# A change to a kernel

A Trainium2 kernel in raw Bass. Each change is traced through the code before it is run; then its result is given, and at the end why.

## The inputs

From the reference program:

~~~python
D_MODEL = 1024
BATCH = 1
SEQ = 512
DEPTH = 1
MIX_WIDTH = D_MODEL
CONV_WIDTH = MIX_WIDTH // 2
CONV_GROUPS = 8
CONV_K = 3
HGRN_WIDTH = MIX_WIDTH - CONV_WIDTH
HGRN_HEAD_DIM = 128
HGRN_HEADS = HGRN_WIDTH // HGRN_HEAD_DIM
CHUNK = 64
IN_COLS = 3 * CONV_WIDTH + 4 * HGRN_WIDTH
N_MEM = 256
MEM_HEADS = 4
MEM_HEAD_DIM = D_MODEL // MEM_HEADS
PEER_HEADS = 8
PEER_N_KEYS = 128
PEER_N_EXPERTS = PEER_N_KEYS * PEER_N_KEYS
PEER_DK = 128
PEER_TOPK = 16
PEER_BLOCK = 128
EPS = 1e-6
kernel_name = "hymba_conv_hgrn2_memxattn_peer"
_drawn_inputs = setup_inputs
def setup_inputs(seed: int = 0) -> dict:
    key = jax.random.key(seed)
    ks = jax.random.split(key, 24)
    f32 = jnp.float32
    L, D = DEPTH, D_MODEL
    def nrm(k, shape, scale):
        return jax.random.normal(k, shape, f32) * scale
    def gain(k, shape):
        return 1.0 + 0.02 * jax.random.normal(k, shape, f32)
    return {
        "x": jax.random.normal(ks[0], (BATCH, SEQ, D), f32),
        "mem": jax.random.normal(ks[1], (BATCH, N_MEM, D), f32),
        "mix_norm_w": gain(ks[2], (L, D)),
        "w_in": nrm(ks[3], (L, D, IN_COLS), D ** -0.5),
        "conv_w": nrm(ks[4], (L, CONV_K, CONV_WIDTH), CONV_K ** -0.5),
        "conv_norm_w": gain(ks[5], (L, CONV_WIDTH)),
        "hgrn_lb_logits": 0.1 * jax.random.normal(ks[6], (L + 1, HGRN_WIDTH), f32),
        "hgrn_norm_w": gain(ks[7], (L, HGRN_WIDTH)),
        "w_out": nrm(ks[8], (L, MIX_WIDTH, D), MIX_WIDTH ** -0.5),
        "xattn_norm_w": gain(ks[9], (L, D)),
        "mem_norm_w": gain(ks[10], (L, D)),
        "wq_mem": nrm(ks[11], (L, D, D), D ** -0.5),
        "wkv_mem": nrm(ks[12], (L, D, 2 * D), D ** -0.5),
        "wo_mem": nrm(ks[13], (L, D, D), D ** -0.5),
        "ffn_norm_w": gain(ks[14], (L, D)),
        "peer_w_query": nrm(ks[15], (L, D, PEER_HEADS * 2 * PEER_DK), D ** -0.5),
        "peer_sub_keys": nrm(ks[16], (L, PEER_HEADS, 2, PEER_N_KEYS, PEER_DK), PEER_DK ** -0.5),
        "peer_down": nrm(ks[17], (L, PEER_N_EXPERTS, D), D ** -0.5),
        "peer_up": nrm(ks[18], (L, PEER_N_EXPERTS, D), 0.5),
        "final_norm_w": gain(ks[19], (D,)),
    }
def setup_inputs(seed=0):
    import zlib
    import numpy as np
    out = dict(_drawn_inputs(seed))
    spreads = {}
    factors = {'hgrn_lb_logits': 4.178,
     'hgrn_norm_w': 3.102,
     'xattn_norm_w': 6.272,
     'mem_norm_w': 5.1,
     'final_norm_w': 8.062,
     'ffn_norm_w': 7.712}
    for name, (base, spread) in spreads.items():
        noise = np.random.default_rng([zlib.crc32(name.encode()), seed]).standard_normal(out[name].shape)
        drawn = base * np.exp(spread * noise) if base else spread * noise
        out[name] = __import__('jax').numpy.asarray(drawn.astype(out[name].dtype))
    for name, factor in factors.items():
        out[name] = (out[name] * factor).astype(out[name].dtype)
    return out
~~~

## The kernel

This version passes the check below. Parts that the changes do not touch are left out, as marked.

~~~python
from contextlib import ExitStack
import concourse.bass as bass
from concourse import mybir
F32 = mybir.dt.float32
F32R = mybir.dt.float32r
BF16 = mybir.dt.bfloat16
U32 = mybir.dt.uint32
ALU = mybir.AluOpType
ACT = mybir.ActivationFunctionType
AX_X = mybir.AxisListType.X
P = 128
D = 1024
KC = D // P
SEQ = 512
NT = SEQ // P
# ... lines 16 to 25 left out
NK = 128
# ... lines 27 to 29 left out
RING = 4
FRONT = 84
RAW0, RAW = 68, 8
QPOS = RAW0 + RAW
USED = FRONT + RAW
ST = NT - 1
DT = NT - 1
# ... lines 37 to 43 stand in the diff
STEPS = DN // TB
HOTS = 3
PER_GROUP = 6
GROUPS = STEPS // PER_GROUP
DURING = AHEAD + PER_GROUP * GROUPS
DCH = DN // CH
FAR = DCH - 1
GT = 4
# ... lines 52 to 73 stand in the diff
FIRST_GATHER = 0
KEEP = 16
SPILL = NK - KEEP
def row_stream():
    stream, own, edge = [], 0, 0
    for k in range(ROWS):
        if edge < EDGE_SLOTS and k >= FIRST_EDGE:
            stream.append((True, edge))
# ... lines 82 to 90 left out
def build(nc, x_in, mem_in, vecs_in, final_in, ffn_in, front_w, keys_in, down_in, down_rows, up_in, out, gate_dram, hid_dram):
    ctx = ExitStack()
    with ctx:
        def sem(name):
            return ctx.enter_context(nc.semaphore(name))
        KB = 256
        with ExitStack() as over:
# ... lines 98 to 101 left out
            w_low = aliased("w_low", 28, [RING, D], 0)
            w_hi = aliased("w_high", 44, [RING, D], 44)
            hT_half = [aliased("hT_high", 60, [KC, SEQ], 60), aliased("hT_low", 76, [KC, SEQ], 76)]
# ... lines 105 to 120 left out
        kept = ctx.enter_context(nc.sbuf_tensor("kept", [P, 44 * KB], F32))
        under_w = ctx.enter_context(nc.sbuf_tensor("under_w", [P, 16 * KB], F32))
        arena = ctx.enter_context(nc.sbuf_tensor("arena", [P, int(147.5 * KB)], F32))
        psum = ctx.enter_context(nc.psum_tensor("psum", [P, 8, 512], F32))
        def at(kb, n, *dims):
            where, kb = (kept, kb) if kb < 44 else (under_w, kb - 44) if kb < 60 else (arena, kb - 60)
            a = where[:, int(kb * KB):int(kb * KB) + n]
            if len(dims) == 2:
                return a.rearrange("p (a b) -> p a b", a=dims[0])
            if len(dims) == 3:
                return a.rearrange("p (a b c) -> p a b c", a=dims[0], b=dims[1])
            return a
# ... lines 133 to 148 left out
        ring = at(28, RING * D, RING, D)
        hn = at(92, NT * D, NT, D)
# ... lines 151 to 183 left out
                self.hk = at(small + 6, rows * P, rows, P)
        dense_k, sparse_k = TopK(108, 124, 5), TopK(184, 92, 2)
        hk = dense_k.hk
        esum = at(27.75, 16)
# ... lines 188 to 200 stand in the diff
        fin_out = at(60, NT * D, NT, D)
        iota2 = psum[:, 3, 0:P].bitcast(BF16).rearrange("p (j r) -> p j r", r=2)
        gate_ps = psum[:, 3, P:P + 3 * P // 2]
        pieces = gate_ps.bitcast(BF16).rearrange("p (n q r) -> p n q r", q=3, r=2)
# ... lines 205 to 212 left out
        hid_ones = [at(156, 10 * DN, 10, DN), at(133, 3 * DN, 3, DN)] + [at(kb, DN, 1, DN) for kb in (114, 205.5, 138)]
        hid_kept = [at(kb, DN) for kb in [156 + 1.5 * j for j in range(10)] + [133, 134.5, 136, 114, 205.5, 138]]
        uraw = at(76, RING_U * D, RING_U, D)
        wraw = at(108, 4 * DN, 4, DN)
        gates = [at(kb, FAR * GT * CH, FAR, GT * CH) for kb in (116, 45, 50, 55)]
        hidr = at(60, 4 * DN, 4, DN)
        ld_mem, ld_vec, ld_fin, ld_last = (sem(n) for n in ("ld_mem", "ld_vec", "ld_fin", "ld_keys_and_ffn"))
        ld_x = [sem(f"ld_x{t}") for t in range(NT)]
# ... lines 221 to 227 stand in the diff
        ld_c = [sem(f"ld_up_rows{j}") for j in range(RING_C)]
        dot_done, gel3_ready, sparse_added = sem("dot_done"), sem("gel3_ready"), sem("sparse_added")
        up_high, up_low = sem("up_high"), sem("up_low")
        consts = sem("consts")
        class Norm:
            def __init__(self, name, src, dst, hT, tiles, gain, col, banks):
                self.src, self.dst, self.hT, self.tiles, self.gain, self.col, self.banks = src, dst, hT, tiles, gain, col, banks
                self.root, self.h, self.tr, self.high, self.ready = (
                    sem(f"{name}_{s}") for s in ("root", "h", "transposed", "high", "ready"))
# ... lines 237 to 245 left out
        bank_free = sem("bank_free")
        i_out, k_out, v_out = sem("i_out"), sem("k_out"), sem("v_out")
        rows_done = sem("i_and_v_done")
        lb_step = sem("lower_bound_step")
        fg_ready, logf_ready, G_ready, expG_ready, qk_ready = (
            sem(n) for n in ("fg_ready", "logf_ready", "G_ready", "expG_ready", "qk_ready"))
        conv_y, conv_sq, conv_sum, conv_root = (sem(n) for n in ("conv_y", "conv_sq", "conv_sum", "conv_root"))
        ke_tr, ke_out, a_done, a_ready = (sem(n) for n in ("ke_tr", "ke_out", "a_done", "a_ready"))
        u_done, s_ready, o_done, o_sq, o_sum, o_root = (
            sem(n) for n in ("u_done", "s_ready", "o_done", "o_sq", "o_sum", "o_root"))
        product_done, x_added_to = sem("output_product_done"), sem("x_mixed_then_attended")
        MIXED, MIX_PRODUCTS = 2 * NT, NT + 1
        q_out, sc_done, sc_max, sc_exp, p_ready, p_tr, pT_out, ao_done, ao_out = (
            sem(n) for n in ("q_out", "sc_done", "sc_max", "sc_exp", "p_ready", "p_tr", "pT_out", "ao_done", "ao_out"))
        qp_high, kv_high, kv_low = (sem(n) for n in ("q_then_p_high", "k_and_v_high", "k_and_v_low"))
        qp_out, pk_done, pk_out = sem("qp_out"), sem("pk_done"), sem("pk_out")
        KS = 4
        qs_out = sem("qs_out")
        best_ready, e_ready, hk_ready, hk_tr, hkT_out = (
            sem(n) for n in ("best_ready", "e_ready", "hk_ready", "hk_tr", "hkT_out"))
        hot_ready, gate_done, gate_out = (sem(n) for n in ("hot_ready", "gate_done", "gate_out"))
        stored = [sem(f"gates_stored{s}") for s in range(2)]
        ld_up = [sem(f"ld_up{s}") for s in range(RING_U)]
        ld_gate = [sem(f"ld_gate{s}") for s in range(4)]
        ld_hid = [sem(f"ld_hid{s}") for s in range(4)]
        hid_stored = [sem(f"hid_stored{s}") for s in range(2)]
        gelu_out, w_raw, w_high, w_ready, up_done, out_done, x_added = (
            sem(n) for n in ("gelu_out", "w_raw", "w_high", "w_ready", "up_done", "out_done", "x_added"))
        ao_high, y_high, y_ready = sem("ao_high"), sem("y_high"), sem("y_ready")
        fin_root, fin_y, out_stored = (sem(n) for n in ("fin_root", "fin_y", "out_stored"))
        edge_moved, edge_ones = sem("edge_moved"), sem("edge_ones")
        dve_step, act_step, pool_step = sem("dve_step"), sem("act_step"), sem("pool_step")
        class Steps:
            def __init__(self, eng, own):
                self.eng, self.own, self.n = eng, own, 0
            def put(self, ins):
                ins.then_inc(self.own, 1)
                self.n += 1
            def end(self):
                self.eng.wait_ge(self.own, self.n)
# ... lines 286 to 291 stand in the diff
        def kv_part(n):
            if n < 4:
                return [a[:, 2 * n:2 * n + 2, :] for a in (KT_half[0], KT, KT_half[1])]
# ... lines 295 to 297 left out
        def _(sp):
            def load_block(b, s):
                sp.dma_start(ring[:, s, :], front_w[bass.ds(b, 1)].rearrange("b p n -> (b p) n")).then_inc(wt[s], 16)
            def load_down(i, s):
                sp.dma_start(ring[:, s, :], down_in[bass.ds(i, 1)].rearrange("b p n -> (b p) n")).then_inc(wt[s], 16)
# ... lines 303 to 320 left out
            def load_up(i, s):
                sp.dma_start(uraw[:, up_slot(s), :], up_in[bass.ds(i, 1)].rearrange("b p n -> (b p) n")).then_inc(ld_up[s], 16)
            def load_gates(i, s):
                sp.dma_start(gates[s], gate_dram[:, :, bass.ds(i * CH, GT * CH)]).then_inc(ld_gate[s], 16)
            def load_hid(i, s):
                sp.dma_start(hidr[:, s, 0:DE], hid_dram[bass.ds(i, 1)].rearrange("b p n -> (b p) n")).then_inc(ld_hid[s], 16)
# ... lines 327 to 382 left out
        def _(pool):
# ... lines 384 to 398 left out
            def low(b, s):
                pool.wait_ge(high_ready, b + 1)
                nc.gpsimd.tensor_tensor(w_low[:, s, :], ring[:, s, :], w_hi[:, s, :].bitcast(F32),
                                        ALU.subtract).then_inc(low_ready, 1)
            nc.gpsimd.memset(aT, 0.0).then_inc(consts, 1)
            def kv_low_part(n):
                pool.wait_ge(kv_high, n + 1)
                high, raw, lo = kv_part(n)
                nc.gpsimd.tensor_tensor(lo, raw, high.bitcast(F32), ALU.subtract).then_inc(kv_low, 1)
# ... lines 408 to 410 left out
            for b in range(40, 56):
                low(b, b % 4)
                if b < 46:
                    kv_low_part(b - 40)
                elif b >= 54:
                    kv_low_part(b - 54 + 6)
            with pool.Fori(14, FRONT // 4) as r:
# ... lines 418 to 435 stand in the diff
                if i == FIRST_GATHER:
                    pool.wait_ge(idx_ready, 1)
                    while k < 5:
                        down_row(k)
                        k += 1
                if i == FIRST_GATHER + 1:
                    while k < RING_A:
                        if k == 5:
                            pool.wait_ge(pk_done, KS + 4 * DT)
                        down_row(k)
                        k += 1
                while k < DOTS_A and i > FIRST_GATHER and (k - RING_A) * (AHEAD - 8 - FIRST_GATHER) < (i - FIRST_GATHER - 1) * (DOTS_A - RING_A):
                    down_row(k)
                    k += 1
            pool.wait_ge(hk_ready, DT - 1)
            pool.wait_ge(hk_tr, DT - 1)
            while k < DOTS_A + RING_B:
# ... lines 453 to 463 stand in the diff
                if k < RING:
                    pool.wait_ge(block_used, USED + NK - RING + k + 1)
                elif k == RING:
                    pool.wait_ge(block_used, USED + NK)
                if RING <= k < RING_C:
                    pool.wait_ge(up_done, k - RING + 1)
                if RING + 2 <= k < RING_C:
                    pool.wait_ge(w_raw, 2 * (3 if k == RING + 2 else 6))
                if k >= RING_C:
                    pool.wait_ge(sparse_added, k - RING_C + 1)
# ... lines 474 to 479 stand in the diff
            act.sem_inc(bank_free, 4)
            act.sem_inc(gelu_out, 2)
            act.sem_inc(gate_out, 3)
            step = Steps(act, act_step)
            def square(u, t):
                step.end()
                step.put(nc.scalar.activation(junk, u.src[:, t, :], ACT.Square, accum_out=ss[:, u.col + t:u.col + t + 1]))
# ... lines 487 to 491 left out
            def norm_tiles(u, landed, count):
                for t in range(u.tiles):
                    act.wait_ge(landed[t], count[t])
# ... lines 495 to 502 left out
            def high(b, s, landed):
                act.wait_ge(wt[s], landed)
                nc.scalar.activation(w_hi[:, s, :], ring[:, s, :], ACT.Copy).then_inc(high_ready, 1)
            def high_up(i, s, landed):
                act.wait_ge(ld_up[s], landed)
                nc.scalar.activation(up_hi[:, s % 4, :], uraw[:, up_slot(s), :], ACT.Copy).then_inc(up_high, 1)
            def weight_high(i, s):
                act.wait_ge(w_raw, i * 2 + 2)
                nc.scalar.activation(wgt_half[0][:, s, :], wraw[:, s, :], ACT.Copy).then_inc(w_high, 1)
            def ahead(b):
# ... lines 513 to 604 left out
            def kv_high_part(n):
# ... lines 606 to 609 left out
                high, raw, _ = kv_part(n)
# ... lines 611 to 632 left out
            def attention_exp(h):
# ... lines 634 to 636 left out
                for t in range(NT):
                    bank = 2 * ((h + 1) % 2) + t // 2
# ... lines 639 to 684 left out
            def query_out(n):
# ... lines 686 to 688 left out
                j, bank = (n + RAW) % 16, 4 + n % 4
# ... lines 690 to 716 left out
            def early(i, s, landed, used, slot_free, done, first=False):
# ... lines 718 to 723 left out
                nc.scalar.activation(hid[s % 2], psum[:, 4 + s % 2, 0:DE], ACT.Gelu).then_inc(gelu_out, 1)
# ... lines 725 to 727 left out
            def early_at(i):
                early(i, i % 4, 16 * ((USED + i + 2) // 4 + 1), USED + i + 1, 16 * (i // 2) if i > 1 else None, i + 3, i == 0)
            def early_tiles(i0, i1):
                with act.Fori(i0 // 4, i1 // 4) as r:
                    for s in range(4):
                        early(r * 4 + s, s, r * 16 + 16 * ((USED + s + 2) // 4 + 1), r * 4 + (USED + s + 1),
# ... lines 734 to 743 stand in the diff
                    .then_inc(hkT_out, 1)
# ... lines 745 to 762 stand in the diff
                    turned_out(CHOSEN[1])
            for i in range(EXP_AT[-1], AHEAD - 1):
                early_at(i)
            act.wait_ge(hk_tr, 2)
            turned_out(CHOSEN[2])
            early_at(AHEAD - 1)
            def store_gates(c, q):
                rows = P // PIECES
                act.dma_start(gate_dram[:, c, q * rows * CH:(q + 1) * rows * CH],
                              stage[:, c % 2, q * rows:(q + 1) * rows, :].rearrange("p i n -> p (i n)"))\
                    .then_inc(stored[c % 2], 16)
            for n in range(STEPS):
# ... lines 775 to 777 left out
                if n == GEL_AT:
                    act.wait_ge(dot_done, EDGE_DONE)
                    step(nc.scalar.activation(edge_gel, edge_dot, ACT.Gelu))
                if GEL_AT <= n < GEL_AT + PARTS:
                    q = n - GEL_AT
                    act.dma_start(edge_back[E0:P, q * EDGE_SLOTS:(q + 1) * EDGE_SLOTS],
                                  edge_gel[q * EDGE:(q + 1) * EDGE, :]).then_inc(edge_moved, 16)
                if n == LAST_TURN:
                    act.wait_ge(hk_tr, DT)
                    turned_out(CHOSEN[0])
                    early_at(AHEAD + n + 1)
                if k == 0 and c >= 2:
                    act.wait_ge(stored[c % 2], 16 * PIECES * (c // 2))
                for m in (2 * n, 2 * n + 1):
                    act.wait_ge(gate_done, m + 1)
# ... lines 793 to 802 left out
            for j in range(KEEP):
                i = SPILL + j
                if j == 0:
                    act.wait_ge(stored[0], 16 * PIECES * ((FAR + 1) // 2))
# ... lines 807 to 812 left out
                nc.scalar.activation(hid_kept[j][:, 0:DE], psum[:, 4 + i % 2, 0:DE], ACT.Gelu).then_inc(gelu_out, 1)
                if i == NK - 4:
                    act.wait_ge(dot_done, ROWS)
                    high_up(0, 0, 16)
# ... lines 817 to 823 stand in the diff
            for s in range(2, 4):
                high_up(s, s, 16)
                weight_high(s, s)
            for u in range(4, RING_U):
# ... lines 828 to 838 stand in the diff
                    act.wait_ge(sparse_added, SLOTS)
                elif n < NT - 1:
                    act.wait_ge(x_added, 2 * t + 2)
# ... lines 842 to 854 left out
        def _(dve):
            step = Steps(dve, dve_step)
            def norm_rows(u):
# ... lines 858 to 862 left out
                if whole < u.tiles:
                    dve.wait_ge(u.root, 2)
                    for c in (slice(0, D // 2), slice(D // 2, D)) if u is not mixn else (slice(0, D),):
                        for t in range(whole, u.tiles):
                            nc.vector.tensor_scalar(u.dst[:, t, c], u.src[:, t, c], rs[:, u.col + t:u.col + t + 1], None,
                                                    ALU.mult).then_inc(u.h, 1)
            def norm_gain(u):
                for k in range(KC):
                    dve.wait_ge(u.high, k + 1)
                    nc.vector.scalar_tensor_tensor(u.hT[1][:, k, 0:u.tiles * P], psum[:, u.banks[k % 4], 0:u.tiles * P],
                                                   vec[:, u.gain + k:u.gain + k + 1], u.hT[0][:, k, 0:u.tiles * P].bitcast(F32),
                                                   ALU.mult, ALU.subtract).then_inc(u.ready, 1)
# ... lines 875 to 919 left out
            def states(h):
                dve.wait_ge(u_done, h + 1)
                for n in range(NCH - 1):
# ... lines 923 to 925 left out
                    else:
                        ins = nc.vector.scalar_tensor_tensor(S[:, h, n + 1, :], S[:, h, n, :], decay[:, h, n:n + 1], u,
# ... lines 928 to 989 left out
            def attended(h):
                for c in range(2):
                    dve.wait_ge(ao_high, 2 * h + c + 1)
                    nc.vector.tensor_tensor(hT_half[1][:, 2 * h + c, :], psum[:, 6 + c, :],
                                            hT_half[0][:, 2 * h + c, :].bitcast(F32), ALU.subtract).then_inc(ao_out, 1)
            def attention_q_low(b):
                dve.wait_ge(qp_high, b + 1)
                nc.vector.tensor_tensor(qT_half[1][:, b, :], psum[:, QB[b % 4], :], qT_half[0][:, b, :].bitcast(F32),
                                        ALU.subtract).then_inc(q_out, 1)
            def attention_p_low(h):
                for m in range(MT):
                    dve.wait_ge(qp_high, KC + MT * h + m + 1)
                    nc.vector.tensor_tensor(pT_half[1][:, h % 2, m, :], psum[:, 4 + m, :], pT_half[0][:, h % 2, m, :].bitcast(F32),
                                            ALU.subtract).then_inc(pT_out, 1)
# ... lines 1004 to 1019 left out
            for n, t in enumerate(TILES_LAST):
                residual(MIX_PRODUCTS, 1, t, n)
                if n == 1:
                    dve.wait_ge(ffns.root, 1)
                    nc.vector.tensor_scalar(hn[:, ST, :], x[:, ST, :], rs[:, ffns.col:ffns.col + 1], None, ALU.mult)\
                        .then_inc(ffns.h, 1)
            norm_rows(ffnn)
            dve.wait_ge(ffns.high, 1)
            nc.vector.tensor_tensor(hT_half[1][:, :, DN:SEQ], hT_s, hT_half[0][:, :, DN:SEQ].bitcast(F32), ALU.subtract)\
                .then_inc(ffns.high, 1)
# ... lines 1030 to 1040 stand in the diff
                        dve.wait_ge(edge_moved, 16 * PARTS)
                        step(nc.vector.tensor_tensor(h_chunks, edge_h, ffn_row.rearrange("p (k n) -> p k n", k=KC), ALU.mult))
# ... lines 1043 to 1049 stand in the diff
                for values, vals, index in lists:
                    step.put(nc.vector.max(vals[:, 0:8], values))
                k = dots(k, between[0])
                step.end()
                for values, vals, index in lists:
                    step.put(nc.vector.max_index(index[:, 0:8], vals[:, 0:8], values))
                    step.put(nc.vector.match_replace(values, vals[:, 0:8], values, NEG))
# ... lines 1057 to 1130 left out
            nc.vector.scalar_tensor_tensor(idx3.bitcast(U32), sparse_k.hk[:, 0, :], float(NK), sparse_k.hk[:, 1, :],
                                           ALU.mult, ALU.add).then_inc(idx_ready, 1)
# ... lines 1133 to 1137 left out
            dve.wait_ge(pk_out, KS + 4 * DT)
            kd = 0
            def gate_pieces(gate, where, rest):
                step(nc.vector.tensor_scalar(where[:, 0, :].bitcast(U32), gate.bitcast(U32), UPPER, None, ALU.bitwise_and))
                step(nc.vector.tensor_tensor(rest, gate, where[:, 0, :], ALU.subtract))
                step(nc.vector.tensor_scalar(where[:, 1, :].bitcast(U32), rest.bitcast(U32), UPPER, None, ALU.bitwise_and))
                nc.vector.tensor_tensor(where[:, 2, :], rest, where[:, 1, :], ALU.subtract).then_inc(hk_ready, 1)
            for n, t in enumerate(CHOSEN):
                kd = choose(score[:, t, :], dense_k, kd, DOTS_SCORES, DOTS_CAND, DOTS_HOT, hk if n else hk_last, max(n - 1, 0))
                if n:
                    step(gates_of(dense_k, gate_f, n + 2))
                    gate_pieces(gate_f, hk[:, 2:5, :], gate_r)
# ... lines 1150 to 1157 stand in the diff
                    return hkT[:, q, n * PAIRS:(n + 1) * PAIRS, :].rearrange("p n (j r) -> p n j r", j=1).to_broadcast([P, PAIRS, P, 2])
                if n:
                    dve.wait_ge(hot_ready, 2 * n)
                if n % (P // TB) == 0:
                    t = n // (P // TB)
                    step.put(nc.vector.tensor_copy(
# ... lines 1164 to 1171 left out
                nc.vector.tensor_tensor(
                    hot_g[:, s], hot_i.rearrange("p (n q) i r -> p n q i r", q=1).to_broadcast(each),
                    pieces[:, m:m + PAIRS].rearrange("p n q (i r) -> p n q i r", i=1).to_broadcast(each), ALU.mult)\
                    .then_inc(hot_ready, 1)
            for n in range(STEPS):
                if n == 0:
                    dve.wait_ge(hkT_out, 2 * (DT - 1))
                if n == DN // TB - P // TB:
# ... lines 1180 to 1193 stand in the diff
                nc.vector.memset(ones_of[:, :, DE:DN], 1.0).then_inc(edge_ones, 1)
            def low_up(i, s):
                dve.wait_ge(up_high, i + 1)
                nc.vector.tensor_tensor(up_lo[:, up_slot(s), :], uraw[:, up_slot(s), :], up_hi[:, s % 4, :].bitcast(F32),
                                        ALU.subtract).then_inc(up_low, 1)
            def sparse_up(k, s, landed, added):
                dve.wait_ge(ld_c[s], landed)
                if added is not None:
                    dve.wait_ge(sparse_added, added)
                nc.vector.scalar_tensor_tensor(x[:, ST, :], rows_c[s], w3[:, bass.ds(k, 1)], x[:, ST, :],
                                               ALU.mult, ALU.add).then_inc(sparse_added, 1)
            def weigh(i, s, quad, gate_landed, landed, block, kept_hid=None):
                dve.wait_ge(ld_gate[quad], gate_landed)
                if kept_hid is None:
                    dve.wait_ge(ld_hid[s % 4], landed)
                else:
                    dve.wait_ge(gelu_out, landed)
                h = hidr[:, s % 4, :] if kept_hid is None else kept_hid
                nc.vector.tensor_tensor(
                    wraw[:, s % 4, 0:FAR * CH].rearrange("p (c n) -> p c n", n=CH),
                    h[:, 0:FAR * CH].rearrange("p (c n) -> p c n", n=CH),
                    gates[quad][:, :, (s % 4) * CH:(s % 4 + 1) * CH], ALU.mult).then_inc(w_raw, 1)
                nc.vector.tensor_tensor(
                    wraw[:, s % 4, FAR * CH:].rearrange("p (i n) -> p i n", i=1),
                    h[:, FAR * CH:].rearrange("p (i n) -> p i n", i=1),
                    stage[:, FAR % 2, bass.ds(block, 1), :], ALU.mult).then_inc(w_raw, 1)
            def weight_low(i, s):
                dve.wait_ge(w_high, i + 1)
                nc.vector.tensor_tensor(wgt_half[1][:, s, :], wraw[:, s, :], wgt_half[0][:, s, :].bitcast(F32),
                                        ALU.subtract).then_inc(w_ready, 1)
            dve.wait_ge(gate_out, 2 * STEPS + 3)
            dve.wait_ge(edge_ones, len(hid_ones))
            weigh(0, 0, 0, 16, SPILL + 3, SPILL, hid_kept[0])
            for s in range(15):
                low_up(s, s % RING_U)
                weigh(s + 1, s + 1, (s + 1) // 4, 16, SPILL + s + 4, SPILL + s + 1, hid_kept[s + 1])
# ... lines 1230 to 1241 stand in the diff
                    weight_low(r * 16 + (s - 1), (s - 1) % 4)
                    sparse_up(r * 16 + (s - 2), (s - 2) % 8, r * 32 + 16 * ((s - 2) // 8 + 1), r * 16 + (s - 2))
            low_up(NK - 1, RING_U - 1)
            weight_low(NK - 1, 3)
            for k in (NK - 2, NK - 1):
                sparse_up(k, k % 8, 16 * (NK // RING_C), k)
            def accumulate(o):
                dve.wait_ge(out_done, o + 1)
                xs = x[:, o // 2, (o % 2) * 512:(o % 2 + 1) * 512]
                nc.vector.tensor_tensor(xs, xs, psum[:, o, :], ALU.add).then_inc(x_added, 1)
            def final(n, t, halves=(slice(0, D),)):
                dve.wait_ge(fin_root, n + 1)
                for c in halves:
                    nc.vector.scalar_tensor_tensor(fin_out[:, t, c], x[:, t, c], rs[:, t:t + 1], fin_w[:, c],
                                                   ALU.mult, ALU.mult).then_inc(fin_y, 1)
# ... lines 1257 to 1271 left out
        def _(pe):
# ... lines 1273 to 1280 left out
            def turn_tiles(u):
# ... lines 1282 to 1289 left out
                pe.wait_ge(u.h, u.tiles + 2 if u is attn else u.tiles)
            def turn(u):
                turn_tiles(u)
                for k in range(4, KC):
                    pe.wait_ge(u.ready, k - 3)
                    turn_chunk(u, k)
            def three(out, lhs, rhs, first, last):
# ... lines 1297 to 1304 stand in the diff
                ins.then_inc(block_used, 1)
            def turned_columns(u, b, bank):
                turn_tiles(u)
                if u is mixn:
                    keep_warm(1)
                pe.wait_ge(low_ready, b + 1)
# ... lines 1311 to 1318 left out
            def rows(b, lhs, banks, k0, tile_done=None, order=None):
                pe.wait_ge(low_ready, b + 1)
# ... lines 1321 to 1545 left out
            for c in range(4 * DT):
                g, t = KEY_ORDER[c // DT], c % DT
                pe.wait_ge(qp_out, max(c // DT * 4 + 4, {4: 13, 5: 14}.get(PB[c], 0)))
                if c >= 4:
                    pe.wait_ge(pk_out, KS + (c - 1 if c >= 10 else c - 3))
                for hp in range(4 * g, 4 * g + 4):
# ... lines 1552 to 1560 stand in the diff
                    pe.wait_ge(gate_out, n * 2 + (m + 1))
                    for t in range(4 * m, 4 * m + 4):
                        for q in range(3):
                            ins = nc.tensor.matmul(psum[:, (2 * h + m) % 3, t % 4 * P:(t % 4 + 1) * P],
                                                   hot_j[:, h % HOTS, t // 2, :, t % 2], hot_g[:, h % HOTS, t // 2, q, :, t % 2],
                                                   start=(q == 0), stop=(q == 2))
                    ins.then_inc(gate_done, 1)
# ... lines 1568 to 1571 left out
            def second_product(i, s, first=False):
                pe.wait_ge(up_low, i + 1)
                pe.wait_ge(w_ready, i + 1)
                for o in range(2 * DT):
                    if first and o in (4, 5):
                        pe.wait_ge(gelu_out, NK + o - 3)
                    ins = three(psum[:, o, :], *up_operands(o, s), first, False)
                ins.then_inc(up_done, 1)
# ... lines 1580 to 1599 left out
            pe.wait_ge(hkT_out, 2 * (DT - 1))
# ... lines 1601 to 1604 left out
            for n in range(LAST_TURN // 12 * 12, STEPS):
                if n != LAST_TURN + 1:
                    first_product(AHEAD + n, n % 4)
                if n == LAST_TURN:
                    pe.wait_ge(gate_out, 2 * n + 3)
                    turn_indices(DT, hk_last, split_last)
# ... lines 1611 to 1619 stand in the diff
                second_product(s, s)
            with pe.Fori(1, NK // RING_U - 1) as r:
                for s in range(RING_U):
                    second_product(r * RING_U + s, s)
            for s in range(RING_U - 2):
                second_product(NK - RING_U + s, s)
            pe.wait_ge(up_low, NK)
            pe.wait_ge(w_ready, NK)
# ... lines 1628 to 1670 left out
~~~

## The check

Each version is built for the chip and then run in the instruction-level simulator with its race detector on. The run must end, and the outputs must be finite and agree with the reference within bounds. A version can fail by a data race, a semaphore race, a deadlock, NaN or inf, wrong values, a read of memory that it has not written, or a refusal by the build. The simulator fills memory that was never written with NaN and refuses most reads of bytes that still belong to an earlier tile.

## Change 1, to the kernel above

~~~diff
--- before.py
+++ after.py
@@ -37,7 +37,7 @@
 DN = DT * P
 TILES_LAST = (ST, 0, 1, 2)
 CHOSEN = (DT - 1,) + tuple(range(DT - 1))
-EXP_AT = (16, 32, 52)
+EXP_AT = (16, 36, 56)
 TURN_AT = (20, 40, 60)
 AHEAD = TURN_AT[-1]
 TB = 8
@@ -52,22 +52,28 @@
 PIECES = 8
 PIECES_AT = (1, 1, 1, 1, 1, 1, 2, 0)
 SLOTS = PH * TK
-RING_A, RING_B, RING_C = 7, 4, 8
+RING_A, RING_B, RING_E, RING_C = 7, 4, 5, 8
+RING_L = 3
 RING_U = 8
-EDGE = 32
+EDGE = 64
 PARTS = P // EDGE
 EDGE_SLOTS = SLOTS // PARTS
 DE = DN - EDGE
-E0, E_BASE = P - EDGE, P - 32
-ROWS = SLOTS + EDGE_SLOTS
-FIRST_EDGE = 44
-GEL_AT, SPLIT_AT, LAST_TURN = 12, 20, 28
-DOTS_SCORES = (3, 3, 3, 3)
+E0 = P - EDGE
+LATE = 40
+LATE_FROM, LATE_GEL, LATE_W = 16, 56, 64
+OWN = SLOTS - LATE
+ROWS = OWN + EDGE_SLOTS
+FIRST_EDGE = 24
+GEL_AT, SPLIT_AT, LAST_TURN = 25, 27, 28
+DOTS_SCORES = (2, 2, 2, 2)
 DOTS_CAND = (1, 1, 1, 1)
-DOTS_HOT = 6
-DOTS_A = DT * (sum(DOTS_SCORES) + sum(DOTS_CAND) + DOTS_HOT)
-DOTS_STEP = (0, 0) + (2,) * 10 + (1, 2, 2) * 12
-DOTS_END = (1,) * 14
+DOTS_HOT = 4
+DOTS_LULL = 6
+DOTS_A = DT * (sum(DOTS_SCORES) + sum(DOTS_CAND) + DOTS_HOT) + DOTS_LULL
+DOTS_STEP = (0, 0) + (1, 2) * 23
+DOTS_END = (3, 2) * 5 + (2, 2)
+DOTS_E = DOTS_A + 68
 ROWS1, COLS2 = 3, 4
 CANDS = ROWS1 * TK + (TK - ROWS1) * COLS2
 UPPER = 0xFFFF0000
@@ -188,13 +194,15 @@
         hkT = at(132.5, 5 * DN // 2).bitcast(BF16).rearrange("p (a n r) -> p a n r", a=5, r=2)
         hid = [at(138, DE), at(204, DE)]
         hk_last, split_last = at(136.25, 2 * P, 2, P), at(26, 3 * P, 3, P)
-        edge_idx, edge_dot, edge_gel = (at(137.25 + 0.125 * j, EDGE_SLOTS) for j in range(3))
+        edge_idx, edge_dot, edge_gel = (at(137.25 + 0.25 * j, EDGE_SLOTS) for j in range(3))
         idx_last, edge_back = at(17, SLOTS), at(18, SLOTS)
         edge_h, own_h = (at(kb, KC * SEQ, KC, SEQ)[:, :, DN:SEQ] for kb in (60, 76))
         idx3, gate3, dot3, gel3, w3 = (at(23.5 + 0.5 * j, SLOTS) for j in range(5))
         ffn_row = at(180, D)
         rows_a = [at(184 + 4 * j if j < 5 else 152 + 4 * j, D) for j in range(RING_A)]
         rows_b = [at(116 + 4 * j, D) for j in range(RING_B)]
+        rows_e = [at(kb, D) for kb in (108, 140, 144, 148, 152)]
+        rows_l = [at(kb, D) for kb in (164, 168, 133)]
         rows_c = [at(kb, D) for kb in (28, 32, 36, 40, 68, 72, 156, 160)]
         h_row = psum[:, 6:8, :].rearrange("p a b -> p (a b)")
         h_chunks = psum[:, 6:8, :].rearrange("p a (k n) -> p (a k) n", k=KC // 2)
@@ -221,7 +229,7 @@
         wt = [sem(f"weight_slot{s}") for s in range(RING)]
         block_used = sem("block_used")
         high_ready = sem("high_ready")
-        low_ready = sem("low_ready")
+        low_ready, end_low_ready = sem("low_ready"), sem("end_low_ready")
         idx_ready = sem("idx_ready")
         ld_a = [sem(f"ld_down_rows_a{j}") for j in range(RING_A)]
         ld_b = [sem(f"ld_down_rows_b{j}") for j in range(RING_B)]
@@ -286,6 +294,19 @@
             def __call__(self, ins):
                 self.put(ins)
                 self.end()
+        def dve_low(i):
+            return DURING <= i < DURING + len(DOTS_END) and i % 2 == 1
+        def row_place(k):
+            if k < DOTS_A:
+                return rows_a[k % RING_A], ld_a[k % RING_A], k // RING_A, k - RING_A if k >= RING_A else None
+            if k < DOTS_E:
+                j = k - DOTS_A
+                return rows_b[j % RING_B], ld_b[j % RING_B], j // RING_B, k - RING_B if j >= RING_B else None
+            j, turn = (k - DOTS_E) % (RING_B + RING_E), (k - DOTS_E) // (RING_B + RING_E)
+            if j < RING_B:
+                return rows_b[j], ld_b[j], (DOTS_E - DOTS_A) // RING_B + turn, k - (RING_B + RING_E if turn else RING_B)
+            return rows_e[j - RING_B], ld_a[j - RING_B], len(range(j - RING_B, DOTS_A, RING_A)) + turn, k - (RING_B + RING_E) if turn else None
+        LATE_BASE = [sum(row_place(k)[1] is ld_b[j] for k in range(ROWS)) for j in range(RING_L)]
         block = ctx.enter_context(nc.Block())
         def up_slot(u):
             return (u + RING_U // 2) % RING_U
@@ -418,18 +439,18 @@
                 for s in range(4):
                     low(r * 4 + s, s)
             def down_row(k):
-                if k < DOTS_A:
-                    slot, landed, ring, ahead = k % RING_A, ld_a, rows_a, RING_A
-                else:
-                    slot, landed, ring, ahead = (k - DOTS_A) % RING_B, ld_b, rows_b, RING_B
-                if k - ahead >= (0 if k < DOTS_A else DOTS_A):
-                    pool.wait_ge(dot_done, k - ahead + 1)
+                tile, landed, _, before = row_place(k)
+                if before is not None:
+                    pool.wait_ge(dot_done, before + 1)
+                elif k == DOTS_E + RING_B:
+                    pool.wait_ge(gate_done, 2 * STEPS)
+                elif k == DOTS_E + RING_B + 1:
+                    pool.wait_ge(stored[0], 16 * PIECES * ((FAR + 1) // 2))
                 edge, j = STREAM[k]
                 if edge and j == 0:
                     pool.wait_ge(edge_moved, 2 * 16 * PARTS)
-                nc.gpsimd.indirect_dma_start(ring[slot], None, down_rows, bass.IndirectOffsetOnAxis(
-                    (edge_idx if edge else idx3)[:, j:j + 1].bitcast(U32), 0))\
-                    .then_inc(landed[slot], 16)
+                nc.gpsimd.indirect_dma_start(tile, None, down_rows, bass.IndirectOffsetOnAxis(
+                    (edge_idx if edge else idx3)[:, j:j + 1].bitcast(U32), 0)).then_inc(landed, 16)
             k = 0
             for i in range(AHEAD + 2):
                 low(FRONT + i, i % 4)
@@ -453,11 +474,15 @@
                 down_row(k)
                 k += 1
             for i in range(AHEAD + 2, NK):
-                low(FRONT + i, i % 4)
-                for _ in range(DOTS_STEP[i - AHEAD] if i < DURING else DOTS_END[i - DURING] if i - DURING < len(DOTS_END) else ROWS):
+                if not dve_low(i):
+                    low(FRONT + i, i % 4)
+                for _ in range(DOTS_STEP[i - AHEAD] if i < DURING else DOTS_END[i - DURING] if i - DURING < len(DOTS_END) else 0):
                     if k < ROWS:
                         down_row(k)
                         k += 1
+                if DURING + 2 <= i < DURING + 2 + RING_E and k < ROWS:
+                    down_row(k)
+                    k += 1
             assert k == ROWS
             up_rows = up_in.rearrange("b p n -> (b p) n")
             for k in range(SLOTS):
@@ -474,6 +499,15 @@
                 nc.gpsimd.indirect_dma_start(rows_c[k % RING_C], None, up_rows,
                                              bass.IndirectOffsetOnAxis(idx3[:, k:k + 1].bitcast(U32), 0))\
                     .then_inc(ld_c[k % RING_C], 16)
+                d = k - LATE_FROM - 4
+                if 0 <= d < LATE:
+                    if d == 0:
+                        pool.wait_ge(w_raw, 2 * KEEP)
+                    if d >= RING_L:
+                        pool.wait_ge(dot_done, ROWS + d - RING_L + 1)
+                    nc.gpsimd.indirect_dma_start(rows_l[d % RING_L], None, down_rows,
+                                                 bass.IndirectOffsetOnAxis(idx3[:, OWN + d:OWN + d + 1].bitcast(U32), 0))\
+                        .then_inc(ld_b[d % RING_L], 16)
         @block.scalar
         def _(act):
             act.dma_start(vec, vecs_in).then_inc(ld_vec, 16)
@@ -734,10 +768,11 @@
                               r * 32 + 16 * (s // 2), r * 4 + (s + 3))
             for i in range(4):
                 early_at(i)
-            for q in range(PARTS):
+            for q in range(4):
                 early_at(4 + q)
-                act.dma_start(edge_h[q * EDGE:(q + 1) * EDGE], hn[E0:P, DT - 1, :].rearrange("p (k n) -> p k n", k=KC))\
-                    .then_inc(edge_moved, 16)
+                if q < PARTS:
+                    act.dma_start(edge_h[q * EDGE:(q + 1) * EDGE], hn[E0:P, DT - 1, :].rearrange("p (k n) -> p k n", k=KC))\
+                        .then_inc(edge_moved, 16)
             def turned_out(t):
                 here = slice(t * P // 2, (t + 1) * P // 2)
                 nc.scalar.activation(hkT[:, 0:4, here, :], psum[:, 0, :].rearrange("p (a n r) -> p a n r", a=4, r=2), ACT.Copy)\
@@ -745,18 +780,18 @@
                 nc.scalar.activation(hkT[:, 4, here, :], psum[:, 2, 0:P].rearrange("p (n r) -> p n r", r=2), ACT.Copy)\
                     .then_inc(hkT_out, 1)
             for n in range(DT):
-                early_tiles((4 + PARTS, TURN_AT[0], TURN_AT[1])[n], EXP_AT[n])
+                early_tiles((8, TURN_AT[0], TURN_AT[1])[n], EXP_AT[n])
                 act.wait_ge(best_ready, n + 2)
                 nc.scalar.activation(dense_k.ebest, dense_k.ebest, ACT.Exp).then_inc(e_ready, 1)
                 if n == 0:
                     early_at(EXP_AT[0])
-                    for q in range(PARTS):
-                        if q < 3:
-                            early_at(EXP_AT[0] + 1 + q)
+                    for q in range(3):
+                        early_at(EXP_AT[0] + 1 + q)
                         if q == 0:
                             act.wait_ge(idx_ready, 2)
-                        act.dma_start(edge_idx[q * EDGE:(q + 1) * EDGE, :],
-                                      idx_last[E0:P, q * EDGE_SLOTS:(q + 1) * EDGE_SLOTS]).then_inc(edge_moved, 16)
+                        if q < PARTS:
+                            act.dma_start(edge_idx[q * EDGE:(q + 1) * EDGE, :],
+                                          idx_last[E0:P, q * EDGE_SLOTS:(q + 1) * EDGE_SLOTS]).then_inc(edge_moved, 16)
                 elif n == 1:
                     early_tiles(EXP_AT[n], TURN_AT[n])
                     act.wait_ge(hk_tr, 1)
@@ -817,7 +852,7 @@
                     weight_high(0, 0)
                 if i == NK - 3:
                     act.wait_ge(dot_done, ROWS)
-                    nc.scalar.activation(gel3, dot3, ACT.Gelu).then_inc(gel3_ready, 1)
+                    nc.scalar.activation(gel3[:, 0:OWN], dot3[:, 0:OWN], ACT.Gelu).then_inc(gel3_ready, 1)
                 if i == NK - 2:
                     high_up(1, 1, 16)
                     weight_high(1, 1)
@@ -828,11 +863,16 @@
                 act.wait_ge(up_done, u - 3)
                 high_up(u, u, 16)
                 weight_high(u, u % 4)
-            with act.Fori(1, NK // RING_U) as r:
-                for s in range(RING_U):
-                    act.wait_ge(up_done, r * RING_U + (s - 3))
-                    high_up(r * RING_U + s, s, r * 16 + 16)
-                    weight_high(r * RING_U + s, s % 4)
+            def up_highs(r0, r1):
+                with act.Fori(r0, r1) as r:
+                    for s in range(RING_U):
+                        act.wait_ge(up_done, r * RING_U + (s - 3))
+                        high_up(r * RING_U + s, s, r * 16 + 16)
+                        weight_high(r * RING_U + s, s % 4)
+            up_highs(1, LATE_GEL // RING_U)
+            act.wait_ge(dot_done, ROWS + LATE)
+            nc.scalar.activation(gel3[:, OWN:SLOTS], dot3[:, OWN:SLOTS], ACT.Gelu).then_inc(gel3_ready, 1)
+            up_highs(LATE_GEL // RING_U, NK // RING_U)
             act.preload_act_table_set("natural_log_exp_and_others")
             for n, t in enumerate(TILES_LAST):
                 if t == ST:
@@ -1030,11 +1070,8 @@
             norm_gain(ffnn)
             def dots(first, count):
                 for k in range(first, first + count):
-                    if k < DOTS_A:
-                        slot, landed, ring, n = k % RING_A, ld_a, rows_a, k // RING_A
-                    else:
-                        slot, landed, ring, n = (k - DOTS_A) % RING_B, ld_b, rows_b, (k - DOTS_A) // RING_B
-                    dve.wait_ge(landed[slot], 16 * (n + 1))
+                    tile, landed, n, _ = row_place(k)
+                    dve.wait_ge(landed, 16 * (n + 1))
                     edge, j = STREAM[k]
                     if k == FIRST_EDGE:
                         dve.wait_ge(dot_done, k)
@@ -1043,7 +1080,7 @@
                     elif k == EDGE_DONE:
                         dve.wait_ge(dot_done, k)
                         step(nc.vector.tensor_copy(h_chunks, own_h))
-                    nc.vector.tensor_tensor_reduce(ring[slot], ring[slot], h_row, 1.0, 0.0, ALU.mult, ALU.add,
+                    nc.vector.tensor_tensor_reduce(tile, tile, h_row, 1.0, 0.0, ALU.mult, ALU.add,
                                                    (edge_dot if edge else dot3)[:, j:j + 1]).then_inc(dot_done, 1)
                 return first + count
             def top16(lists, k, between):
@@ -1150,8 +1187,9 @@
                 else:
                     nc.vector.scalar_tensor_tensor(idx_last.bitcast(U32), hk_last[:, 0, :], float(NK), hk_last[:, 1, :],
                                                    ALU.mult, ALU.add).then_inc(idx_ready, 1)
-                    step.put(nc.vector.memset(edge_back[E_BASE:P, :], 1.0))
+                    step.put(nc.vector.memset(edge_back[E0:P, :], 1.0))
                     step(gates_of(dense_k, split_last[:, 2, :], n + 2))
+            kd = dots(kd, DOTS_LULL)
             assert kd == DOTS_A
             def hots(n, s):
                 def index(q):
@@ -1180,14 +1218,20 @@
                     dve.wait_ge(hkT_out, 2 * DT)
                 if n == SPLIT_AT:
                     dve.wait_ge(edge_moved, 3 * 16 * PARTS)
-                    step(nc.vector.tensor_tensor(split_last[E_BASE:P, 2, :], split_last[E_BASE:P, 2, :], edge_back[E_BASE:P, :],
+                    step(nc.vector.tensor_tensor(split_last[E0:P, 2, :], split_last[E0:P, 2, :], edge_back[E0:P, :],
                                                  ALU.mult))
                     gate_pieces(split_last[:, 2, :], split_last, idx_last)
                 if n >= HOTS:
                     dve.wait_ge(gate_done, 2 * (n + 1 - HOTS))
                 hots(n, n % HOTS)
                 kd = dots(kd, DOTS_STEP[n])
-            kd = dots(kd, ROWS - kd)
+            for i in range(DURING, DURING + len(DOTS_END)):
+                if dve_low(i):
+                    dve.wait_ge(high_ready, FRONT + i + 1)
+                    nc.vector.tensor_tensor(w_low[:, i % 4, :], ring[:, i % 4, :], w_hi[:, i % 4, :].bitcast(F32),
+                                            ALU.subtract).then_inc(end_low_ready, 1)
+                kd = dots(kd, DOTS_END[i - DURING])
+            assert kd == ROWS
             dve.wait_ge(gate_done, 2 * STEPS)
             dve.wait_ge(stored[0], 16 * PIECES * ((FAR + 1) // 2))
             for ones_of in hid_ones:
@@ -1230,12 +1274,24 @@
                 weight_low(s, s % 4)
                 if s == 0:
                     dve.wait_ge(gel3_ready, 1)
-                    step(nc.vector.tensor_tensor(w3, gel3, gate3, ALU.mult))
+                    step(nc.vector.tensor_tensor(w3[:, 0:OWN], gel3[:, 0:OWN], gate3[:, 0:OWN], ALU.mult))
                 else:
                     sparse_up(s - 1, (s - 1) % 8, 16 * ((s - 1) // 8 + 1), s - 1 if s > 1 else None)
             dve.wait_ge(block_used, USED + NK)
             step(nc.vector.memset(hidr[:, :, DE:DN], 1.0))
-            with dve.Fori(1, NK // 16) as r:
+            for u in range(16, LATE_W):
+                low_up(u - 1, (u - 1) % RING_U)
+                weigh(u, u % 16, u % 16 // 4, u // 16 * 16 + 16, (u - 16) // 4 * 16 + 16, u - KEEP)
+                weight_low(u - 1, (u - 1) % 4)
+                if LATE_FROM <= u < LATE_FROM + LATE:
+                    d = u - LATE_FROM
+                    dve.wait_ge(ld_b[d % RING_L], 16 * (LATE_BASE[d % RING_L] + d // RING_L + 1))
+                    nc.vector.tensor_tensor_reduce(rows_l[d % RING_L], rows_l[d % RING_L], h_row, 1.0, 0.0, ALU.mult, ALU.add,
+                                                   dot3[:, OWN + d:OWN + d + 1]).then_inc(dot_done, 1)
+                sparse_up(u - 2, (u - 2) % 8, 16 * ((u - 2) // 8 + 1), u - 2)
+            dve.wait_ge(gel3_ready, 2)
+            step(nc.vector.tensor_tensor(w3[:, OWN:SLOTS], gel3[:, OWN:SLOTS], gate3[:, OWN:SLOTS], ALU.mult))
+            with dve.Fori(LATE_W // 16, NK // 16) as r:
                 for s in range(16):
                     low_up(r * 16 + (s - 1), (s - 1) % RING_U)
                     weigh(r * 16 + s, s, s // 4, r * 16 + 16, r * 64 + (16 * (s // 4 + 1) - 64), r * 16 + (s - KEEP))
@@ -1297,8 +1353,8 @@
                 nc.tensor.matmul(out, lhs[0], rhs[0], start=first, stop=False)
                 nc.tensor.matmul(out, lhs[0], rhs[1], start=False, stop=False)
                 return nc.tensor.matmul(out, lhs[1], rhs[0], start=False, stop=last)
-            def columns(b, s, rhs, n, bank):
-                pe.wait_ge(low_ready, b + 1)
+            def columns(b, s, rhs, n, bank, lows=None):
+                pe.wait_ge(low_ready, b + 1 if lows is None else lows)
                 for k in range(KC):
                     ins = three(psum[:, bank, 0:n], [w[:, s % 4, k * P:(k + 1) * P] for w in w_half],
                                 [r[:, k, 0:n] for r in rhs], k == 0, k == KC - 1)
@@ -1552,9 +1608,9 @@
                     ins = nc.tensor.matmul(psum[:, PB[c], hp % 4 * NK:(hp % 4 + 1) * NK], qpT[:, hp, t * P:(t + 1) * P],
                                            keysT[:, hp, :], start=True, stop=True)
                 ins.then_inc(pk_done, 1)
-            def first_product(i, s):
+            def first_product(i, s, lows=None):
                 pe.wait_ge(gelu_out, i + 1)
-                columns(i + FRONT, s, hT_half, DE, 4 + s % 2)
+                columns(i + FRONT, s, hT_half, DE, 4 + s % 2, lows)
             def gate_step(n, h):
                 pe.wait_ge(hot_ready, n * 2 + 2)
                 for m in range(2):
@@ -1611,9 +1667,10 @@
                     first_product(AHEAD + n + 1, (n + 1) % 4)
                     pe.wait_ge(hkT_out, 2 * DT)
                 gate_step(n, n % 12)
-            with pe.Fori(DURING // 4, NK // 4) as r:
-                for s in range(4):
-                    first_product(r * 4 + s, s)
+            for i in range(DURING, NK):
+                if dve_low(i):
+                    pe.wait_ge(end_low_ready, sum(dve_low(j) for j in range(i + 1)))
+                first_product(i, i % 4, FRONT + sum(not dve_low(j) for j in range(i + 1)))
             pe.wait_ge(gate_out, 2 * STEPS + 3)
             second_product(0, 0, first=True)
             for s in range(1, RING_U):
~~~

### Trace

1. Hunks in order.
- `EXP_AT` becomes (16, 36, 56).
- `EDGE` 64, `PARTS` 2, `EDGE_SLOTS` 64, `DE` 320, `E0` 64. `LATE` 40, `OWN` 88, `ROWS` 152. New dot counts, `FIRST_EDGE` 24, `GEL_AT`/`SPLIT_AT` 25/27.
- Edge tiles at 0.25 spacing; new `rows_e`, `rows_l`.
- Semaphore `end_low_ready`; helpers `dve_low`, `row_place`, `LATE_BASE`.
- Pool: `down_row`, skipped lows, late gathers on `ld_b`.
- ACT: loops over 4 and 3 with `q < PARTS`; split `gel3`; split up loop.
- DVE: `row_place` dots, lull dots, `E0` slices, six lows, unrolled u = 16..63 with late dots, split `w3`.
- PE: `lows` argument, unrolled end.

2. Totals. `DOTS_A` = 3*(8+4+4)+6 = 54. `DOTS_STEP` has 48 entries and sums to 69; `DOTS_END` has 12 and sums to 29. 54+69+29 = 152 = `ROWS`, so both DVE asserts hold. Pool issues 58 rows up front, then 69 through i = 107, making 127. From i = 108 it issues 3, 2, 4, 3, 4, 3, 4, 2, reaching 152.

3. Edge shapes. `edge_h[q*64:...]` takes [64, 8, 128] from `hn[64:128]`. `edge_idx` takes 64 columns per part, and `edge_back[64:128]` receives them back. The tiles span 137.25 to 138.0. `hk_last` ends at 137.25 and `hid[0]` starts at 138: they abut without overlap. DVE operands at partitions 64..127 all start in one quadrant, so the Vector page's warning about inputs in different quadrants does not apply.

4. Can `edge_moved` be met by mixed DMAs? The totals are 32, 64 and 96. The DVE first waits for row 24's `landed`, and Pool issued that row only after `edge_moved` 64, so its own wait for 32 cannot pass on a mixture. The third group is issued after `act.wait_ge(dot_done, EDGE_DONE)`.

5. Does the early edge start deadlock? Row 24 is issued when 17*52 < (i-1)*47, so at i = 20. Low 20 needs the high made in early 18, and the second `edge_idx` DMA follows early 18. `idx_ready` 2 needs only the first choice's 16 dots, rows 0..15, with row 15 issued at i = 10. No cycle.

6. Pool's dot waits against `EXP_AT`. Before exp 0, ACT needs low 15, so the rows of i = 14: k = 18 waits for dot 12. Exp 1 needs low 35, so i = 34: k = 36 waits for dot 30. Exp 2 needs low 55, so i = 54: row 53 waits for dot 47. The DVE can supply 16, 32 and 48 dots if `choose` runs its hot dots before the exp wait. The calls `gates_of(dense_k, gate_f, n + 2)` carry that count and come after `choose`, which suggests so. The body is left out.

7. The turn at 40 is tighter. Product 39 needs low 39, hence the rows of i = 38: k = 40 waits for dot 34, while the second choice ends at 32. The third choice must run two dots before it waits for `hk_tr` 1. Its last argument, `max(n - 1, 0)`, travels beside `hk`, so the wait plausibly guards the `hk` writes after the score dots. That line is left out.

8. Split timing. If edges are contiguous, as the shown condition suggests, `EDGE_DONE` = 88. After n = 24 the dots are 54+34 = 88. ACT passes n = 25 and stores at 25 and 26; its gate waits there need hots 25 and 26, already issued before the DVE waits at n = 27 with 91 dots. PE turns at 28 and the DVE needs `hkT_out` 6 only at n = 32. The order holds.

9. `row_place`. Rows 122..125 stay in `rows_b` behind k-4; 126..130 enter `rows_e`. Row 131 returns to `rows_b[0]`, last held by 122, which is k-9. The semaphore counts match: `ld_b` has 17 earlier turns each, `ld_a[j]` has `len(range(j, 54, 7))`. Row 126 at 108 waits for `gate_done` 96. Row 127 at 140 waits for `stored[0]` 384, the three even chunks, and Pool order covers 128..130.

10. End phase, cycle question. `dve_low` is true for 109, 111, ..., 119. At i = 113 Pool's last row 145 waits for dot 137. The DVE gets there after `high_ready` for 113, which needs product 110: Pool lows 110 and 112 are done, and DVE lows 109 and 111 are done. At i = 115 row 151 waits for 143 dots, reached after high 115, needing product 112. Both resolve. At i = 119 the DVE has 152 dots.

11. The PE counts. For i = 109 it waits for `end_low_ready` 1 and `low_ready` 84+109-0 = 193, since j = 0..108 contribute 109 Pool lows. For i = 127 the threshold is 84+122 = 206, exactly what Pool produces. `w_low` slot reuse goes through `high_ready`, and PE increments `block_used` only after the DVE low. Whether an omitted SP line waits on `low_ready` cannot be seen; the visible reuse counters are `block_used`.

12. New late buffers. `rows_l` at 164, 168 and 133 overlaps `hid_kept` (156..171, 133..137.5). Their last reads are `weigh` 0..15, and `pool.wait_ge(w_raw, 2 * KEEP)` closes that. `rows_c` ends at 164. `wraw` spans 108..114, and `gates[0]` starts at 116. Stage 0's stores were waited for. Locations of `up_hi`, `wgt_half` and `fin_w` are left out.

13. Is `h_row` intact late? It is PSUM banks 6 and 7. `second_product` writes `range(2 * DT)`, banks 0..5. The PSUM page asks that engines stay apart by bank and quadrant; they do. After `EDGE_DONE`, `h_chunks` holds `own_h`, the right row for own slots.

14. Late lockstep. At u the DVE needs gather d = u-16, issued at Pool k = u+4 after `sparse_added` u-3; the DVE has made u-2. First trip: needs 13, has 14. Gather d >= 3 waits for dot 152+d-2, and d are done. Last: u = 55, d = 39, k = 59, needs 52, has 53. `LATE_BASE` adds earlier `ld_b` increments, and the DMAs sharing a semaphore are serialised by `dot_done`, as the DMA page advises for one semaphore per in-flight slot.

15. Late Gelu. ACT finishes highs through 55, needing `w_raw` 112 from `weigh(55)`, which precedes dot 39. It then waits for 192 dots, all done at u = 55. The DVE needs high 56 only at u = 57. `w3[88:]` is ready after u = 63, when the sparse rows have reached 61.

16. The unrolled loop's numbers. u = 16: gate 32, hid 16, block 0, equal to r = 1, s = 0. u = 63: gate 64, hid 16*11+16 = 192, and the old form gives 3*64+64-64 = 192. The Fori resumes at 4.

17. Weighing. No fault appears in the printed lines. The riskiest new access is the late gather over `hid_kept`, closed by `w_raw` 32. What remains is hidden: the `hk_tr` wait in `choose` and any SP wait on `low_ready`, either of which would show as a hang. The forecast is a pass.

Verdict before the run: it passes the check (chance of passing: 77 in 100).

### Result

The version passed the check.

## Why change 1 passed

A near version deadlocked:

~~~text
DeadlockException: Deadlock detected!
simulate(): machine quiescent with 10 timeline(s) still parked — deadlock:
  The program has branches, so an instruction said to be still to come may never run.
  Core 0: PE is stuck at I-13123 (EventSemaphore, just before kernel.py:1353): end_low_ready (Sem115) is 6 and must be >= 7. Everything found on this core that adds to it has run; DVE I-6255 (TensorTensor, kernel.py:1231) is the last in program order.
[cut]
~~~

From that version to this one:

~~~diff
--- before.py
+++ after.py
@@ -296,5 +296,5 @@
                 self.end()
         def dve_low(i):
-            return DURING <= i < NK - 6 and i % 2 == 1
+            return DURING <= i < DURING + len(DOTS_END) and i % 2 == 1
         def row_place(k):
             if k < DOTS_A:
~~~

The fragile place is the end phase, where the six odd blocks 109 to 119 move from Pool to DVE. Three programs must agree on that set. Pool skips a block under `if not dve_low(i):`, PE waits for `sum(dve_low(j) for j in range(i + 1))`, and DVE makes the lows only inside `for i in range(DURING, DURING + len(DOTS_END)):`. With `DURING` = 60 + 48 = 108 and 12 entries in `DOTS_END`, that loop covers 108 to 119. The line `return DURING <= i < DURING + len(DOTS_END) and i % 2 == 1` gives the helper the same range, so DVE adds 6 to `end_low_ready` and PE asks for at most 6. Pool brings `low_ready` to 84 + 122 = 206, which is what PE asks for at 127.

The near version bounds the helper by `NK - 6` = 122. Block 121 then counts as a DVE low: Pool skips it, PE waits for 7, and the DVE loop has ended at 119. The message says exactly this: `end_low_ready (Sem115) is 6 and must be >= 7`, with everything that adds to it already run. The rule, that a wait cannot exceed the increments the program makes, comes from the code's counts and the message. The pass settles nothing about a chip.

The trace in hindsight. The forecast was right. Steps 10 and 11 decided it: they list the DVE lows 109 to 119 and match the PE thresholds, 193 at block 109 and 206 at block 127. They do not state the final `end_low_ready` value, 6 against 6, which is the count that the near version breaks. The ranking in step 17 names the late gather as riskiest; its closing line, `pool.wait_ge(w_raw, 2 * KEEP)`, is sound, but no run shows it broken.

Steps 6, 7, 8, 11 and 12 leaned on left-out lines: the `choose` body, the construction of `STREAM`, SP's waits and some tile locations. The pass settles, for the simulator, that the `hk_tr` order inside `choose` and SP's reuse of the ring cause no hang.

To carry over. When a change moves some blocks of a loop to another engine by a predicate, count the blocks it selects against the trips of the loop that makes them, and compare the last wait value with the total of increments.
